# A change to a kernel

A Trainium2 kernel in raw Bass for eight cores. Each change is traced through the code before it is run; then its result is given, and at the end why.

## The reference

~~~python
import jax, jax.numpy as jnp
from jax import lax
import numpy as np
D_MODEL = 2048
BATCH = 2
SEQ = 4096
DEPTH = 1
CHUNK = 64
SGU_BLOCK = 128
D_SGU = D_MODEL // 2
SGU_HEADS = 8
SGU_HEAD_DIM = D_SGU // SGU_HEADS
D_POOL = D_MODEL // 2
POOL_WINDOWS = (2, 4, 8, 16)
POOL_GROUPS = len(POOL_WINDOWS)
POOL_GROUP_DIM = D_POOL // POOL_GROUPS
D_FF = -(-8 * D_MODEL // (3 * 256)) * 256
D_IN = 2 * D_SGU + D_POOL + 2 * D_MODEL
EPS = 1e-6
kernel_name = "hybrid_sgu_pool_gated_block"
def rms_norm(x, g):
    xf = x.astype(jnp.float32)
    y = xf * lax.rsqrt(jnp.mean(xf * xf, axis=-1, keepdims=True) + EPS)
    return (y * g.astype(jnp.float32)).astype(x.dtype)
def layer_norm(x, g, b):
    xf = x.astype(jnp.float32)
    mu = jnp.mean(xf, axis=-1, keepdims=True)
    xc = xf - mu
    y = xc * lax.rsqrt(jnp.mean(xc * xc, axis=-1, keepdims=True) + EPS)
    return (y * g.astype(jnp.float32) + b.astype(jnp.float32)).astype(x.dtype)
def sgu_mixer(u, v, ln_g, ln_b, w_s, b_s):
    bsz, s, _ = v.shape
    nb = s // SGU_BLOCK
    v = layer_norm(v, ln_g, ln_b)
    idx = jnp.arange(SGU_BLOCK)
    mask = (idx[:, None] // CHUNK) >= (idx[None, :] // CHUNK)
    w = jnp.where(mask[None], w_s, 0)
    vb = v.reshape(bsz, nb, SGU_BLOCK, SGU_HEADS, SGU_HEAD_DIM)
    mixed = jnp.einsum('hij,bnjhd->bnihd', w, vb) + b_s.T[None, None, :, :, None]
    return u * mixed.reshape(bsz, s, D_SGU)
def pool_mixer(p, w_pool, scale):
    bsz, s, _ = p.shape
    pf = p.astype(jnp.float32)
    c = jnp.cumsum(pf, axis=1)
    count = jnp.arange(1, s + 1, dtype=jnp.float32)
    means = []
    for gi, w in enumerate(POOL_WINDOWS):
        cg = c[..., gi * POOL_GROUP_DIM:(gi + 1) * POOL_GROUP_DIM]
        lag = jnp.pad(cg[:, :s - w], ((0, 0), (w, 0), (0, 0)))
        means.append((cg - lag) / jnp.minimum(count, w)[None, :, None])
    pooled = (jnp.concatenate(means, axis=-1) - pf).astype(p.dtype)
    pooled = pooled.reshape(bsz, s, POOL_GROUPS, POOL_GROUP_DIM)
    y = jnp.einsum('bsgc,gcd->bsgd', pooled, w_pool).reshape(bsz, s, D_POOL)
    return y * scale
def setup_inputs(seed: int = 0) -> dict:
    key = jax.random.key(seed)
    ks = jax.random.split(key, 20)
    f32 = jnp.float32
    def nrm(k, shape, fan_in):
        return jax.random.normal(k, shape, f32) * (fan_in ** -0.5)
    def gain(k, shape):
        return 1.0 + 0.02 * jax.random.normal(k, shape, f32)
    L = DEPTH
    return {
        "x": jax.random.normal(ks[0], (BATCH, SEQ, D_MODEL), f32),
        "norm1_pre": gain(ks[1], (L, D_MODEL)),
        "w_in": nrm(ks[2], (L, D_MODEL, D_IN), D_MODEL),
        "v_ln_g": gain(ks[3], (L, D_SGU)),
        "v_ln_b": 0.02 * jax.random.normal(ks[4], (L, D_SGU), f32),
        "sgu_w": nrm(ks[5], (L, SGU_HEADS, SGU_BLOCK, SGU_BLOCK), SGU_BLOCK),
        "sgu_b": gain(ks[6], (L, SGU_HEADS, SGU_BLOCK)),
        "pool_w": nrm(ks[7], (L, POOL_GROUPS, POOL_GROUP_DIM, POOL_GROUP_DIM), POOL_GROUP_DIM),
        "pool_scale": gain(ks[8], (L, D_POOL)),
        "w_a_out": nrm(ks[9], (L, D_SGU, D_MODEL), D_SGU),
        "w_b_out": nrm(ks[10], (L, D_POOL, D_MODEL), D_POOL),
        "w_mix_out": nrm(ks[11], (L, D_MODEL, D_MODEL), D_MODEL),
        "norm1_post": gain(ks[12], (L, D_MODEL)),
        "norm2_pre": gain(ks[13], (L, D_MODEL)),
        "w_ffn_gate": nrm(ks[14], (L, D_MODEL, D_FF), D_MODEL),
        "w_ffn_up": nrm(ks[15], (L, D_MODEL, D_FF), D_MODEL),
        "w_ffn_down": nrm(ks[16], (L, D_FF, D_MODEL), D_FF),
        "norm2_post": gain(ks[17], (L, D_MODEL)),
    }
def reference(x, norm1_pre, w_in, v_ln_g, v_ln_b, sgu_w, sgu_b, pool_w, pool_scale,
              w_a_out, w_b_out, w_mix_out, norm1_post, norm2_pre, w_ffn_gate,
              w_ffn_up, w_ffn_down, norm2_post):
    s1 = D_SGU
    s2 = 2 * D_SGU
    s3 = s2 + D_POOL
    s4 = s3 + D_MODEL
    for l in range(DEPTH):
        h = rms_norm(x, norm1_pre[l])
        z = jnp.einsum('bsd,de->bse', h, w_in[l])
        uv = jax.nn.gelu(z[..., :s2], approximate=False)
        u, v = uv[..., :s1], uv[..., s1:]
        p = z[..., s2:s3]
        gate_a = jax.nn.sigmoid(z[..., s3:s4])
        gate_b = jax.nn.sigmoid(z[..., s4:])
        y_a = sgu_mixer(u, v, v_ln_g[l], v_ln_b[l], sgu_w[l], sgu_b[l])
        y_b = pool_mixer(p, pool_w[l], pool_scale[l])
        merged = (gate_a * jnp.einsum('bsc,cd->bsd', y_a, w_a_out[l])
                  + gate_b * jnp.einsum('bsc,cd->bsd', y_b, w_b_out[l]))
        mix_out = jnp.einsum('bsd,de->bse', merged, w_mix_out[l])
        x = x + rms_norm(mix_out, norm1_post[l])
        h = rms_norm(x, norm2_pre[l])
        hid = (jax.nn.silu(jnp.einsum('bsd,df->bsf', h, w_ffn_gate[l]))
               * jnp.einsum('bsd,df->bsf', h, w_ffn_up[l]))
        ffn_out = jnp.einsum('bsf,fd->bsd', hid, w_ffn_down[l])
        x = x + rms_norm(ffn_out, norm2_post[l])
    return x
~~~

## The kernel

This version passes the check below. Parts that the changes do not touch are left out, as marked.

~~~python
import contextlib
import numpy as np
import ml_dtypes
import concourse.bass as bass
import concourse.mybir as mybir
from concourse.bass_utils import run_bass_kernel_spmd
F32 = mybir.dt.float32
BF16 = mybir.dt.bfloat16
U8 = mybir.dt.uint8
AF = mybir.ActivationFunctionType
ALU = mybir.AluOpType
ESZ = {F32: 4, BF16: 2, U8: 1}
D = 2048
DS = 1024
DFF = 5632
NFC = DFF // 128
EPS = 1e-6
NCORES = 8
TOK = 1024
HT = 512
HALO = 16
ARENA_BYTES = 212736
GRAN = 256
class Op:
    __slots__ = ("eng", "fn", "R", "W", "dma", "group", "deps", "signal", "sem", "sigval", "key", "after", "idx")
    def __init__(self, eng, fn, R, W, dma, group):
        self.eng, self.fn, self.R, self.W, self.dma, self.group = eng, fn, R, W, dma, group
        self.deps = []
        self.signal = False
        self.sem = None
        self.sigval = 0
        self.key = None
        self.after = []
        self.idx = -1
class Sched:
    def __init__(self, nc):
        self.nc = nc
        self.ops = []
# ... lines 39 to 54 left out
        for st, cnt in dims:
            span += (cnt - 1) * abs(st)
        lo = off * es
        hi = (off + span) * es
# ... lines 59 to 66 left out
        for st, cnt in outer:
# ... lines 68 to 79 left out
    def add(self, eng, fn, reads=(), writes=(), dma=False, group=None, after=()):
        R, W = [], []
        for x in reads:
            R.extend(self.res(x))
        for x in writes:
            W.extend(self.res(x))
        op = Op(eng, fn, R, W, dma, group)
        if dma:
            op.key = group if group is not None else ("k", eng) + tuple(W[0])
        op.after = list(after)
        op.idx = len(self.ops)
        self.ops.append(op)
        return op
# ... lines 93 to 134 left out
    def emit(self, sems_ctx):
# ... lines 136 to 152 left out
        for op in self.ops:
            if op.dma and op.group is not None:
                op.sigval = group_total[op.sem]
        semh = {}
# ... lines 157 to 160 left out
        for op in self.ops:
            per_eng.setdefault(op.eng, []).append(op)
        def run(engname, e):
            waited = {}
            for op in per_eng.get(engname, []):
                need = {}
                for d in op.deps:
                    dop = self.ops[d]
                    if need.get(dop.sem, 0) < dop.sigval:
                        need[dop.sem] = dop.sigval
                for s, v in need.items():
                    if waited.get(s, 0) < v:
                        e.wait_ge(semh[s], v)
                        waited[s] = v
                if op.fn is None:
                    continue
                ins = op.fn(e)
                if op.signal:
                    ins.then_inc(semh[op.sem], 16 if op.dma else 1)
        return run
K = 1024
def build_program():
    nc = bass.Bass("TRN2", target_bir_lowering=False)
    def din(name, shape, dt=F32):
        return nc.dram_tensor(name, list(shape), dt, kind="ExternalInput").ap()
    x_ext = din("x_ext", [TOK, D])
    w_v = din("w_v", [2, 128, 16, 512])
    w_u = din("w_u", [8, 128, 16, 128])
    xT = din("xT", [16, 128, HALO + TOK])
    w_pA = din("w_pA", [16, 128, 512])
    w_pB = din("w_pB", [4, 128, 16, 128])
    w_gab = din("w_gab", [16, 128, 48, 128])
    w_pool = din("w_pool", [128, 4, 2, 256])
    w_mix = din("w_mix", [4, 128, 16, 512])
    w_gu = din("w_gu", [NFC, 128, 32, 128])
    w_dn = din("w_dn", [4, 11, 128, 4, 512])
    sgwT_d = din("sgwT", [128, 8, 128])
    sgub_d = din("sgub", [128, 8, 128])
    gp1_d = din("gp1", [128, D])
    gp2_d = din("gp2", [128, D])
    g2_d = din("g2", [128, D])
    tab_d = din("tab", [128, 128])
    ident_d = din("ident", [128, 128], BF16)
    out_d = nc.dram_tensor("out", [TOK, D], F32, kind="ExternalOutput").ap()
    x1_d = [nc.dram_tensor(f"x1_{t}", [128, D], F32, kind="Internal").ap() for t in range(8)]
    with contextlib.ExitStack() as es:
        arena_t = es.enter_context(nc.sbuf_tensor("arena", [128, ARENA_BYTES], U8))
        psum_t = es.enter_context(nc.psum_tensor("psum", [128, 8, 512], F32))
        S = Sched(nc)
        def at(off, nbytes, dtype, pattern=None, **kw):
            off, nbytes = int(off), int(nbytes)
            assert 0 <= off and off + nbytes <= ARENA_BYTES, (off, nbytes)
            v = arena_t[:, off:off + nbytes].bitcast(dtype)
            return v.rearrange(pattern, **kw) if pattern else v
        class Region:
            def __init__(self, lo, hi):
                self.ptr, self.hi = int(lo), int(hi)
            def take(self, nbytes, dtype, pattern=None, **kw):
                off = (self.ptr + GRAN - 1) // GRAN * GRAN
                self.ptr = off + nbytes
                assert self.ptr <= self.hi, (self.ptr, self.hi)
                return at(off, nbytes, dtype, pattern, **kw)
        def PS(b):
            return psum_t[:, b, :]
        def PSB(b):
            return psum_t[:, b, :].bitcast(BF16)
        bank_ctr = [0]
        def nb():
            b = bank_ctr[0]
            bank_ctr[0] = (b + 1) % 8
            return b
# ... lines 232 to 238 left out
        S.fine = (1024, 2048)
        stat = at(1024, 1024, F32)
        stat_ctr = [0]
        def st(n):
            o = stat_ctr[0]
            stat_ctr[0] = o + n
            assert stat_ctr[0] <= 256
            return stat[:, o:o + n]
        def dma(eng, out, in_, group=None, after=()):
            return S.add(eng, lambda e, o=out, i=in_: e.dma_start(out=o, in_=i),
                         reads=[in_], writes=[out], dma=True, group=group, after=after)
        def wavefront(stages, items):
            n, m = len(items), len(stages)
            for step in range(n + m - 1):
                for j in reversed(range(m)):
                    i = step - j
                    if 0 <= i < n:
                        stages[j](items[i])
        def rstd_ops(ssq, rs, P):
            S.add("dve", lambda e: e.tensor_scalar(out=rs[0:P, :], in0=ssq[0:P, :], scalar1=1.0 / D,
                                                   scalar2=EPS, op0=ALU.mult, op1=ALU.add),
                  reads=[ssq], writes=[rs])
            S.add("act", lambda e: e.activation(out=rs[0:P, :], in_=rs[0:P, :], func=AF.Sqrt),
                  reads=[rs], writes=[rs])
            S.add("dve", lambda e: e.reciprocal(out=rs[0:P, :], in_=rs[0:P, :]), reads=[rs], writes=[rs])
        mergedT = at(2 * K, 32 * K, BF16, "p (t k n) -> p t k n", t=8, k=16)
        hT = at(98 * K, 32 * K, BF16, "p (k n) -> p k n", k=16)
        hTh = at(130 * K, 512, BF16, "p (k n) -> p k n", k=16)
        yAT = at(130 * K + 512, 16 * K, BF16, "p (k n) -> p k n", k=8)
        ybT = at(146 * K + 512, 16 * K, BF16, "p (k n) -> p k n", k=8)
        pooledT = at(34 * K, 16 * K, BF16, "p (k n) -> p k n", k=8)
        v_ln = at(50 * K, 16 * K, BF16, "p (t d) -> p t d", t=8)
        Wv = at(66 * K, 32 * K, BF16, "p (c k n) -> p c k n", c=2, k=16)
        sgwT = at(200 * K, 2 * K, BF16, "p (h i) -> p h i", h=8)
        wpool = at(202 * K, 4 * K, BF16, "p (g k n) -> p g k n", g=4, k=2)
        wmix = [at(o * K, 16 * K, BF16, "p (k n) -> p k n", k=16) for o in (34, 50, 170.5, 186.5)]
        gp1 = at(90 * K, 8 * K, F32)
        h2T = at(98 * K, 32 * K, BF16, "p (k n) -> p k n", k=16)
        hid = [at(o * K, 44 * K, BF16, "p (t f n) -> p t f n", t=4, f=NFC) for o in (34, 130)]
        gu_ring = [at((2 + 8 * i) * K, 8 * K, BF16, "p (k n) -> p k n", k=32) for i in range(4)]
        dn_ring = [at(o * K, 4 * K, BF16, "p (k n) -> p k n", k=4)
                   for o in (174, 178, 182, 186, 190, 194, 198, 78, 82, 86, 90, 94)]
        rstd_bc = at(162.5 * K, 4 * K, F32)
        def stage_A():
            L = HALO + TOK
            XS = 4352
            xs = [at(130.5 * K + i * XS, L * 4, F32) for i in range(16)]
            sq = [at(50 * K + i * XS, L * 4, F32) for i in range(2)]
            acc = at(50 * K + 2 * XS, L * 4, F32)
            pj = [at(130.5 * K + i * XS, L * 4, F32) for i in range(7)]
            wA = [at((18 + i) * K, K, BF16) for i in range(16)]
            ringA = [at((2 + 4 * i) * K, 4 * K, BF16, "p (k n) -> p k n", k=16) for i in range(4)]
            sA = at(18 * K, L * 4, F32)
            sB = at(18 * K + XS, L * 4, F32)
            R = Region(170.5 * K, 199 * K)
            vgo = R.ptr
            vg = [R.take(DS * 4, F32) for _ in range(4)]
            ug = [R.take(HT * 4, F32) for _ in range(2)]
            tmpA = [R.take(HT * 4, F32) for _ in range(2)]
            sgub = R.take(8 * 128 * 4, F32, "p (h i) -> p h i", h=8)
            t16 = R.take(HALO * 4, F32)
            rsh = R.take(HALO * 4, F32)
            diag = [at(vgo + i * 512, 512, F32) for i in range(9)]
            R = Region(206.5 * K, 207.5 * K)
            ones = R.take(512, F32)
            identf = R.take(512, F32)
            onesb = at(207.5 * K, 256, BF16)
            rcol = st(9)
            loads = []
            for kc in range(16):
                loads.append(dma("sp", xs[kc], xT[kc]))
            dma("act", tab, tab_d)
            dma("act", ident, ident_d)
            for kc in range(16):
                dma("pool", wA[kc], w_pA[kc], after=[loads[kc - 6]] if kc >= 6 else [])
            for i in range(4):
                dma("pool", ringA[i], w_pB[i], after=[loads[13 if i == 0 else 14]])
            for ct in range(2):
                dma("pool", Wv[:, ct], w_v[ct], after=[loads[15]])
            dma("pool", wpool, w_pool)
            dma("pool", sgwT, sgwT_d)
            S.add("dve", lambda e: e.memset(ones, 1.0), reads=[], writes=[ones])
            S.add("dve", lambda e: e.memset(onesb, 1.0), reads=[], writes=[onesb])
            ra = [0]
            def wtile(src):
                slot = ringA[ra[0] % 4]
                ra[0] += 1
                dma("pool", slot, src)
                return slot
            def halo_mm(bh, j, lhs):
                def mmph(e):
                    ins = None
                    for kc in range(16):
                        ins = e.matmul(PS(bh)[:, j * HALO:(j + 1) * HALO], lhsT=lhs(kc), rhs=hTh[:, kc, :],
                                       start=(kc == 0), stop=(kc == 15))
                    return ins
                return mmph
            def p_evac(c, banks, bh, j):
                p_ = pj[slot_of[c]]
                for hf in range(2):
                    dstp = p_[:, HALO + hf * HT: HALO + (hf + 1) * HT]
                    S.add("act", lambda e, b1=banks[hf], d=dstp: e.activation(out=d, in_=PS(b1), func=AF.Copy),
                          reads=[PS(banks[hf])], writes=[dstp])
                S.add("act", lambda e: e.activation(out=p_[:, 0:HALO], in_=PS(bh)[:, j * HALO:(j + 1) * HALO],
                                                    func=AF.Copy),
                      reads=[PS(bh)], writes=[p_[:, 0:HALO]])
# ... lines 345 to 397 left out
                    def mmp4(e, kc=kc, wk=wk, rhs=rhs, hf=hf):
                        ins = None
                        for j, c in enumerate((4, 5, 6, 7)):
                            ins = e.matmul(PS(banks4[c][hf]), lhsT=wk[:, j * 128:(j + 1) * 128], rhs=rhs,
                                           start=(kc == 0), stop=(kc == 15))
                        return ins
# ... lines 404 to 419 left out
            def p_half(c, hf):
                slot = ringA[c]
                b1 = nb()
                def mmp(e):
                    ins = None
                    for kc in range(16):
                        ins = e.matmul(PS(b1), lhsT=slot[:, kc, :], rhs=hT[:, kc, hf * HT:(hf + 1) * HT],
                                       start=(kc == 0), stop=(kc == 15))
                    return ins
                S.add("pe", mmp, reads=[slot, hT[:, :, hf * HT:(hf + 1) * HT]], writes=[PS(b1)])
                return b1
            def p_halo(c):
                slot = ringA[c]
                b2 = nb()
                S.add("pe", halo_mm(b2, 0, lambda kc: slot[:, kc, :]), reads=[slot, hTh], writes=[PS(b2)])
                return b2
            b00 = p_half(0, 0)
            bcol = nb()
            def mmcol(e):
                ins = None
                for t in range(9):
                    lo, n = (0, HALO) if t == 8 else (HALO + t * 128, 128)
                    ins = e.matmul(PS(bcol)[0:n, t:t + 1], lhsT=acc[:, lo:lo + n], rhs=ones[:, 0:1],
                                   start=True, stop=True)
                return ins
# ... lines 445 to 469 left out
            def mmbc(e):
                ins = None
                for t in range(8):
                    ins = e.matmul(PS(bb[t // 4])[:, (t % 4) * 128:(t % 4 + 1) * 128], lhsT=ones, rhs=diag[t],
                                   start=True, stop=True)
                return e.matmul(PS(bb[2])[:, 0:HALO], lhsT=ones[0:HALO, :], rhs=diag[8][0:HALO, 0:HALO],
                                start=True, stop=True)
# ... lines 477 to 497 left out
            pair = {}
            def v_stats(tb):
                if tb % 2 == 0:
                    pair["mv"], pair["rs"] = st(4), st(2)
# ... lines 502 to 504 left out
                    def mmv(e, ct=ct, b=b):
                        ins = None
                        for kc in range(16):
                            ins = e.matmul(PS(b), lhsT=hT[:, kc, tb * 128:(tb + 1) * 128],
                                           rhs=Wv[:, ct, kc, :], start=(kc == 0), stop=(kc == 15))
                        return ins
# ... lines 511 to 518 left out
                S.add("dve", lambda e: e.bn_aggr(out=o_, in_=bst), reads=[bst], writes=[o_])
            def v_norm(tb, mv, rs):
                S.add("dve", lambda e: e.tensor_scalar(out=rs, in0=mv[:, 1:4:2], scalar1=EPS, scalar2=None, op0=ALU.add),
                      reads=[mv], writes=[rs])
                S.add("act", lambda e: e.activation(out=rs, in_=rs, func=AF.Sqrt), reads=[rs], writes=[rs])
                S.add("dve", lambda e: e.reciprocal(out=rs, in_=rs), reads=[rs], writes=[rs])
                for t in (tb, tb + 1):
                    S.add("dve", lambda e, t=t: e.tensor_scalar(
                        out=v_ln[:, t, :], in0=vg[t % 4], scalar1=mv[:, 2 * (t - tb):2 * (t - tb) + 1],
                        scalar2=rs[:, t - tb:t - tb + 1], op0=ALU.subtract, op1=ALU.mult),
                        reads=[vg[t % 4], mv, rs], writes=[v_ln[:, t, :]])
# ... lines 530 to 551 left out
            v_norm(*prev)
            def u_mm(h, hf, slot):
                b1 = nb()
                def mmu(e):
                    ins = None
                    for kc in range(16):
                        ins = e.matmul(PS(b1), lhsT=slot[:, kc, :], rhs=hT[:, kc, hf * HT:(hf + 1) * HT],
                                       start=(kc == 0), stop=(kc == 15))
                    return ins
# ... lines 561 to 568 left out
                def mmx(e):
                    ins = None
                    for t in range(4):
                        ins = e.matmul(PS(b2)[:, t * 128:(t + 1) * 128],
                                       lhsT=v_ln[:, hf * 4 + t, h * 128:(h + 1) * 128], rhs=sgwT[:, h, :],
                                       start=True, stop=True)
                    return ins
# ... lines 576 to 602 left out
                    def mmb(e, m=m, g=g, b=b, hf=hf):
                        ins = None
                        for kc in range(2):
                            ins = e.matmul(PS(b), lhsT=wpool[:, g, kc, (m % 2) * 128:(m % 2 + 1) * 128],
                                           rhs=pooledT[:, 2 * g + kc, hf * HT:(hf + 1) * HT],
                                           start=(kc == 0), stop=(kc == 1))
                        return ins
# ... lines 610 to 620 left out
        def stage_B():
            sa = [at((166.5 + 2 * i) * K, HT * 4, F32) for i in range(2)]
            sb = [at((202.5 + 2 * i) * K, HT * 4, F32) for i in range(2)]
            units = [at((66 + 4 * i) * K, 4 * K, BF16, "p (k n) -> p k n", k=16) for i in range(6)]
            for d in range(16):
                w3 = [units[(3 * d + j) % 6] for j in range(3)]
                for j in range(3):
                    dma("pool", w3[j], w_gab[d][:, 16 * j:16 * (j + 1), :])
                if d in (2, 4, 6, 8):
                    dma("pool", wmix[d // 2 - 1], w_mix[d // 2 - 1])
                if d == 10:
                    dma("sp", gp1, gp1_d)
                for hf in range(2):
                    tk = slice(hf * HT, (hf + 1) * HT)
                    bs = [hf * 4 + i for i in range(4)]
                    srcs = [(0, 0, hT, 16), (1, 0, hT, 16), (2, 0, yAT, 8), (2, 8, ybT, 8)]
                    for (j, k0, act_, nk), b in zip(srcs, bs):
                        def mmg(e, w=w3[j], k0=k0, a=act_, nk=nk, b=b, tk=tk):
                            ins = None
                            for kc in range(nk):
                                ins = e.matmul(PS(b), lhsT=w[:, k0 + kc, :], rhs=a[:, kc, tk],
                                               start=(kc == 0), stop=(kc == nk - 1))
                            return ins
                        S.add("pe", mmg, reads=[w3[j], act_[:, :, tk]], writes=[PS(b)])
                    saj, sbj = sa[hf], sb[hf]
                    rb = rstd_bc[:, tk]
                    for b, o in ((bs[0], saj), (bs[1], sbj)):
                        S.add("dve", lambda e, b=b, o=o, rb=rb: e.tensor_tensor(out=o, in0=PS(b), in1=rb, op=ALU.mult),
                              reads=[PS(b), rb], writes=[o])
                        S.add("act", lambda e, o=o: e.activation(out=o, in_=o, func=AF.Sigmoid),
                              reads=[o], writes=[o])
                    S.add("dve", lambda e, b=bs[2], o=saj: e.tensor_tensor(out=o, in0=o, in1=PS(b), op=ALU.mult),
                          reads=[saj, PS(bs[2])], writes=[saj])
                    S.add("dve", lambda e, b=bs[3], o=sbj: e.tensor_tensor(out=o, in0=o, in1=PS(b), op=ALU.mult),
                          reads=[sbj, PS(bs[3])], writes=[sbj])
                    dstm = mergedT[:, hf * 4:(hf + 1) * 4, d, :]
                    S.add("dve", lambda e, a=saj, bb=sbj, dd=dstm: e.tensor_tensor(
                        out=dd, in0=a.rearrange("p (t n) -> p t n", t=4), in1=bb.rearrange("p (t n) -> p t n", t=4),
                        op=ALU.add),
                        reads=[saj, sbj], writes=[dstm])
        def stage_CD():
            xr = [at((130 + 8 * i) * K, 8 * K, F32) for i in range(3)]
            xnb = [at((154 + 4 * i) * K, 4 * K, BF16) for i in range(3)]
            mo = [at((66 + 8 * i) * K, 8 * K, F32) for i in range(3)]
            sg = [at((203 + 2 * i) * K, 2 * K, F32) for i in range(2)]
            items = [dict(tb=t, xs=xr[t % 3], xb=xnb[t % 3], mo=mo[(t + 1) % 3], parts=st(4),
                          ssq=st(1), rs=st(1), ssq2=st(1), rs2=st(1)) for t in range(8)]
            def x_load(t):
                if t < 8:
                    dma("sp", items[t]["xs"], x_ext[t * 128:(t + 1) * 128, :])
            g2r = [at(o * K, 4 * K, F32) for o in (166, 202.5)]
            x_load(0)
            for i in range(2):
                dma("sp", g2r[i], g2_d[:, i * 1024:(i + 1) * 1024])
            x_load(1)
            x_load(2)
            def c_mix(it):
                t = it["tb"]
                for et in range(4):
                    b = nb()
                    def mmc(e, b=b, et=et):
                        ins = None
                        for kc in range(16):
                            ins = e.matmul(PS(b), lhsT=mergedT[:, t, kc, :], rhs=wmix[et][:, kc, :],
                                           start=(kc == 0), stop=(kc == 15))
                        return ins
                    S.add("pe", mmc, reads=[wmix[et], mergedT[:, t]], writes=[PS(b)])
                    cols = slice(et * 512, (et + 1) * 512)
                    junk = it["xb"][:, cols]
                    part = it["parts"][:, et:et + 1]
                    S.add("act", lambda e, b=b, j=junk, p=part: e.activation(out=j, in_=PS(b), func=AF.Square,
                                                                             accum_out=p),
                          reads=[PS(b)], writes=[junk, part])
                    S.add("dve", lambda e, b=b, d=it["mo"][:, cols], g=gp1[:, cols]: e.tensor_tensor(
                        out=d, in0=PS(b), in1=g, op=ALU.mult),
                        reads=[PS(b), gp1[:, cols]], writes=[it["mo"][:, cols]])
            def c_chain(it):
                t = it["tb"]
                S.add("dve", lambda e: e.tensor_reduce(out=it["ssq"], in_=it["parts"],
                                                       axis=mybir.AxisListType.X, op=ALU.add),
                      reads=[it["parts"]], writes=[it["ssq"]])
                rstd_ops(it["ssq"], it["rs"], 128)
                S.add("dve", lambda e: e.scalar_tensor_tensor(out=it["xs"], in0=it["mo"], scalar=it["rs"],
                                                              in1=it["xs"], op0=ALU.mult, op1=ALU.add),
                      reads=[it["mo"], it["rs"], it["xs"]], writes=[it["xs"]])
                S.add("act", lambda e: e.activation(out=it["xb"], in_=it["xs"], func=AF.Square,
                                                    accum_out=it["ssq2"]),
                      reads=[it["xs"]], writes=[it["xb"], it["ssq2"]])
                dma("sp", x1_d[t], it["xs"])
                rstd_ops(it["ssq2"], it["rs2"], 128)
                for i in range(2):
                    c_ = slice(i * 1024, (i + 1) * 1024)
                    S.add("dve", lambda e, i=i, c_=c_: e.scalar_tensor_tensor(
                        out=it["xb"][:, c_], in0=it["xs"][:, c_], scalar=it["rs2"], in1=g2r[i],
                        op0=ALU.mult, op1=ALU.mult),
                        reads=[it["xs"][:, c_], it["rs2"], g2r[i]], writes=[it["xb"][:, c_]])
                dstT = h2T[:, :, t * 128:(t + 1) * 128]
                S.add("sp", lambda e: e.dma_start(out=dstT, in_=it["xb"], transpose=True),
                      reads=[it["xb"]], writes=[dstT], dma=True)
                x_load(t + 3)
            def gu_load(f):
                if f < NFC:
                    dma("pool", gu_ring[f % 4], w_gu[f])
            def d_mm(f, hf):
                slot = gu_ring[f % 4]
                b1, b2 = nb(), nb()
                tk = slice(hf * HT, (hf + 1) * HT)
                for b, k0 in ((b1, 0), (b2, 16)):
                    def mmd(e, b=b, k0=k0):
                        ins = None
                        for kc in range(16):
                            ins = e.matmul(PS(b), lhsT=slot[:, k0 + kc, :], rhs=h2T[:, kc, tk],
                                           start=(kc == 0), stop=(kc == 15))
                        return ins
                    S.add("pe", mmd, reads=[slot, h2T[:, :, tk]], writes=[PS(b)])
                sgj = sg[hf]
                S.add("act", lambda e: e.activation(out=sgj, in_=PS(b1), func=AF.Silu),
                      reads=[PS(b1)], writes=[sgj])
                dst = hid[hf][:, :, f, :]
                S.add("dve", lambda e: e.tensor_tensor(out=dst, in0=sgj.rearrange("p (t n) -> p t n", t=4),
                                                       in1=PS(b2).rearrange("p (t n) -> p t n", t=4), op=ALU.mult),
                      reads=[sgj, PS(b2)], writes=[dst])
            for t in range(8):
                c_mix(items[t])
                c_chain(items[t])
            for f in range(4):
                gu_load(f)
            d_mm(0, 0)
            d_mm(1, 0)
            d_mm(2, 0)
            d_mm(3, 0)
            for f in range(4):
                d_mm(f, 1)
                gu_load(f + 4)
            dn = 0
            for f in range(4, NFC):
                d_mm(f, 0)
                d_mm(f, 1)
                gu_load(f + 4)
                if f >= 20 and dn < 12:
                    dn_load(dn)
                    dn += 1
        def dn_load(i):
            if i < 44:
                dma("pool", dn_ring[i % 12], w_dn[i // 11, i % 11])
        def stage_E():
            fo = [at((2 + 6 * t) * K if t < 4 else (98 + 6 * (t - 4)) * K, 6 * K, F32) for t in range(8)]
            gp2 = at(122 * K, 8 * K, F32)
            f3 = [at((203 + 2 * i) * K, 2 * K, F32) for i in range(2)]
            junk = at(202 * K, K, BF16)
            x1 = [at(26 * K, 8 * K, F32)]
            x1 += [at((34 + 11 * t) * K if t < 4 else (130 + 11 * (t - 4)) * K, 8 * K, F32) for t in range(7)]
            parts = [st(4) for _ in range(7)] + [st(5)]
            dma("sp", gp2, gp2_d)
            dma("sp", x1[0], x1_d[0])
            def e_pass(et, tbs, release):
                banks = {t: nb() for t in tbs}
                for fg in range(11):
                    slot = dn_ring[(et * 11 + fg) % 12]
                    def mme(e, slot=slot, fg=fg):
                        ins = None
                        for fl in range(4):
                            fc = fg * 4 + fl
                            for t in tbs:
                                ins = e.matmul(PS(banks[t]), lhsT=hid[t // 4][:, t % 4, fc, :], rhs=slot[:, fl, :],
                                               start=(fc == 0), stop=(fc == NFC - 1))
                        return ins
                    S.add("pe", mme, reads=[slot] + [hid[t // 4][:, t % 4, fg * 4:(fg + 1) * 4, :] for t in tbs],
                          writes=[PS(banks[t]) for t in tbs])
                    if release:
                        dn_load(et * 11 + fg + 12)
                for t in tbs:
                    b = banks[t]
                    g_ = gp2[:, et * 512:(et + 1) * 512]
                    part = parts[t][:, et:et + 1]
                    dst = fo[t][:, et * 512:(et + 1) * 512] if et < 3 else f3[t % 2]
                    S.add("act", lambda e, b=b, p=part: e.activation(out=junk, in_=PS(b), func=AF.Square,
                                                                     accum_out=p),
                          reads=[PS(b)], writes=[junk, part])
                    S.add("dve", lambda e, b=b, d=dst, g_=g_: e.tensor_tensor(out=d, in0=PS(b), in1=g_, op=ALU.mult),
                          reads=[PS(b), g_], writes=[dst])
            def e_out(t):
                ssq, rs = st(1), st(1)
                S.add("dve", lambda e: e.tensor_reduce(out=ssq, in_=parts[t], axis=mybir.AxisListType.X, op=ALU.add),
                      reads=[parts[t]], writes=[ssq])
                rstd_ops(ssq, rs, 128)
                for s_, lo, hi in ((fo[t], 0, 1536), (f3[t % 2], 1536, 2048)):
                    x_ = x1[t][:, lo:hi]
                    S.add("dve", lambda e, s_=s_, x_=x_: e.scalar_tensor_tensor(out=x_, in0=s_, scalar=rs, in1=x_,
                                                                              op0=ALU.mult, op1=ALU.add),
                          reads=[s_, rs, x_], writes=[x_])
                S.add("sp", lambda e: e.dma_start(out=out_d[t * 128:(t + 1) * 128, :], in_=x1[t]),
                      reads=[x1[t]], writes=[("dram", "out", t)], dma=True)
            def e_last():
                t = 7
                halves = [nb(), nb()]
                for hc, b in enumerate(halves):
                    lo = 256 * hc
                    ps = PS(b)[:, 0:256]
                    for fg in range(11):
                        slot = dn_ring[(33 + fg) % 12]
                        def mme(e, slot=slot, fg=fg, lo=lo, ps=ps):
                            ins = None
                            for fl in range(4):
                                fc = fg * 4 + fl
                                ins = e.matmul(ps, lhsT=hid[1][:, 3, fc, :], rhs=slot[:, fl, lo:lo + 256],
                                               start=(fc == 0), stop=(fc == NFC - 1))
                            return ins
# ... lines 829 to 874 left out
        run = S.emit(lambda name: es.enter_context(nc.semaphore("s" + name)))
        with nc.Block() as block:
            @block.sync
            def _(e):
                run("sp", e)
            @block.gpsimd
            def _(e):
                run("pool", e)
            @block.tensor
            def _(e):
                run("pe", e)
            @block.scalar
            def _(e):
                run("act", e)
            @block.vector
            def _(e):
                run("dve", e)
    return nc
def _tile_cols(W, ncol):
    K, N = W.shape
    return np.ascontiguousarray(W.reshape(K // 128, 128, N // ncol, ncol).transpose(2, 1, 0, 3))
def prepare_inputs(x, norm1_pre, w_in, v_ln_g, v_ln_b, sgu_w, sgu_b, pool_w, pool_scale,
                   w_a_out, w_b_out, w_mix_out, norm1_post, norm2_pre, w_ffn_gate,
# ... lines 898 to 900 left out
    W_in = np.asarray(w_in, f32)[0]
    shared = {}
    shared["w_u"] = _tile_cols(W_in[:, 0:1024], 128)
    shared["w_v"] = _tile_cols(W_in[:, 1024:2048], 512)
    shared["w_pB"] = _tile_cols(W_in[:, 2048:2560], 128)
    shared["w_pA"] = np.ascontiguousarray(W_in[:, 2560:3072].reshape(16, 128, 512))
    ga = _tile_cols(W_in[:, 3072:5120], 128)
    gb = _tile_cols(W_in[:, 5120:7168], 128)
    wa = _tile_cols(np.asarray(w_a_out, f32)[0], 128)
    wb = _tile_cols(np.asarray(w_b_out, f32)[0], 128)
    shared["w_gab"] = np.ascontiguousarray(np.concatenate([ga, gb, wa, wb], axis=2))
    pw = np.asarray(pool_w, f32)[0]
    shared["w_pool"] = np.ascontiguousarray(pw.reshape(4, 2, 128, 256).transpose(2, 0, 1, 3))
    shared["w_mix"] = _tile_cols(np.asarray(w_mix_out, f32)[0], 512)
    wg = _tile_cols(np.asarray(w_ffn_gate, f32)[0], 128)
    wu = _tile_cols(np.asarray(w_ffn_up, f32)[0], 128)
    shared["w_gu"] = np.ascontiguousarray(np.concatenate([wg, wu], axis=2))
    wd = np.asarray(w_ffn_down, f32)[0]
    shared["w_dn"] = np.ascontiguousarray(wd.reshape(11, 4, 128, 4, 512).transpose(3, 0, 2, 1, 4))
    sw = np.asarray(sgu_w, f32)[0]
    shared["sgwT"] = np.ascontiguousarray(sw.transpose(2, 0, 1))
    shared["sgub"] = np.ascontiguousarray(np.broadcast_to(np.asarray(sgu_b, f32)[0][None], (128, 8, 128)))
    shared["gp1"] = np.ascontiguousarray(np.broadcast_to(np.asarray(norm1_post, f32)[0][None], (128, D)))
    shared["g2"] = np.ascontiguousarray(np.broadcast_to(np.asarray(norm2_pre, f32)[0][None], (128, D)))
    shared["gp2"] = np.ascontiguousarray(np.broadcast_to(np.asarray(norm2_post, f32)[0][None], (128, D)))
    tab = np.zeros((128, 128), f32)
    tab[:, 0:16] = np.asarray(norm1_pre, f32)[0].reshape(16, 128).T
    tab[:, 32:40] = np.asarray(pool_scale, f32)[0].reshape(8, 128).T
    tab[:, 40:48] = np.asarray(v_ln_g, f32)[0].reshape(8, 128).T
    tab[:, 48:56] = np.asarray(v_ln_b, f32)[0].reshape(8, 128).T
    shared["ident"] = np.eye(128, dtype=f32).astype(ml_dtypes.bfloat16)
    inv_std = np.zeros((4, 16), f32)
    inv_first = np.zeros((4, 16), f32)
# ... lines 934 to 938 left out
    S = x.shape[1]
    cores_per_b = S // TOK
    for c in range(NCORES):
# ... lines 942 to 945 left out
        if q > 0:
            xe[:HALO] = x[b, t0 - HALO:t0]
        m = dict(shared)
        m["x_ext"] = np.ascontiguousarray(x[b, t0:t0 + TOK])
        m["xT"] = np.ascontiguousarray(xe.T.reshape(16, 128, HALO + TOK))
        iv = inv_first if q == 0 else inv_std
        m["tab"] = tab.copy()
        m["tab"][:, 64:128] = iv.reshape(1, 64)
        in_maps.append(m)
    return in_maps
_CACHE = {}
def kernel(**inputs):
    in_maps = prepare_inputs(**inputs)
    if "nc" not in _CACHE:
        _CACHE["nc"] = build_program()
    nc = _CACHE["nc"]
    res = run_bass_kernel_spmd(nc, in_maps, core_ids=list(range(NCORES)))
    x = inputs["x"]
    B, S, _ = x.shape
# ... lines 965 to 971 left out
~~~

## The check

Each version is built for the chip and then run in the instruction-level simulator with its race detector on. The run must end, and the outputs must be finite and agree with the reference within bounds. A version can fail by a data race, a semaphore race, a deadlock, NaN or inf, wrong values, a read of memory that it has not written, or a refusal by the build. The simulator fills memory that was never written with NaN and refuses most reads of bytes that still belong to an earlier tile.

## Change 1, to the kernel above

~~~diff
--- before.py
+++ after.py
@@ -192,7 +192,8 @@
     w_gab = din("w_gab", [16, 128, 48, 128])
     w_pool = din("w_pool", [128, 4, 2, 256])
     w_mix = din("w_mix", [4, 128, 16, 512])
-    w_gu = din("w_gu", [NFC, 128, 32, 128])
+    w_gp = din("w_gp", [(NFC - 2) // 2, 2, 128, 2, 2, 1024])
+    w_gc = din("w_gc", [2, 128, 32, 128])
     w_dn = din("w_dn", [4, 11, 128, 4, 512])
     sgwT_d = din("sgwT", [128, 8, 128])
     sgub_d = din("sgub", [128, 8, 128])
@@ -273,11 +274,18 @@
         wpool = at(202 * K, 4 * K, BF16, "p (g k n) -> p g k n", g=4, k=2)
         wmix = [at(o * K, 16 * K, BF16, "p (k n) -> p k n", k=16) for o in (34, 50, 170.5, 186.5)]
         gp1 = at(90 * K, 8 * K, F32)
-        h2T = at(98 * K, 32 * K, BF16, "p (k n) -> p k n", k=16)
+        h2q = [[at((98 + 16 * kh + 8 * th) * K, 8 * K, BF16, "p (k n) -> p k n", k=8) for th in range(2)]
+               for kh in range(2)]
         hid = [at(o * K, 44 * K, BF16, "p (t f n) -> p t f n", t=4, f=NFC) for o in (34, 130)]
-        gu_ring = [at((2 + 8 * i) * K, 8 * K, BF16, "p (k n) -> p k n", k=32) for i in range(4)]
+        clw = [at((2 + 8 * i) * K, 8 * K, BF16, "p (k n) -> p k n", k=32) for i in range(2)]
+        raw = [at(o * K, 8 * K, BF16, "p (f h m) -> p f h m", f=2, h=2) for o in (82, 26, 18)]
+        wS52 = [at(o * K, 4 * K, BF16, "p (f m) -> p f m", f=2) for o in (90, 198)]
+        wS1 = [at(o * K, 2 * K, BF16) for o in (94, 202)]
+        wS6 = [at(o * K, 2 * K, BF16) for o in (96, 204)]
+        wS7 = [at(o * K, 2 * K, BF16) for o in (78, 80)]
+        hs = [at((174 + 8 * i) * K, 8 * K, BF16, "p (k n) -> p k n", k=8) for i in range(3)]
         dn_ring = [at(o * K, 4 * K, BF16, "p (k n) -> p k n", k=4)
-                   for o in (174, 178, 182, 186, 190, 194, 198, 78, 82, 86, 90, 94)]
+                   for o in (82, 86, 26, 30, 90, 94, 78, 174, 178, 182, 186, 190)]
         rstd_bc = at(162.5 * K, 4 * K, F32)
         def stage_A():
             L = HALO + TOK
@@ -660,15 +668,15 @@
                         reads=[saj, sbj], writes=[dstm])
         def stage_CD():
             xr = [at((130 + 8 * i) * K, 8 * K, F32) for i in range(3)]
-            xnb = [at((154 + 4 * i) * K, 4 * K, BF16) for i in range(3)]
-            mo = [at((66 + 8 * i) * K, 8 * K, F32) for i in range(3)]
-            sg = [at((203 + 2 * i) * K, 2 * K, F32) for i in range(2)]
-            items = [dict(tb=t, xs=xr[t % 3], xb=xnb[t % 3], mo=mo[(t + 1) % 3], parts=st(4),
+            xnb = [at((154 + 4 * i) * K, 4 * K, BF16) for i in range(2)]
+            mo = [at((66 + 8 * i) * K, 8 * K, F32) for i in range(2)]
+            sg = [at((69 + 2 * i) * K, 2 * K, F32) for i in range(2)]
+            items = [dict(tb=t, xs=xr[t % 3], xb=xnb[t % 2], mo=mo[t % 2], parts=st(4),
                           ssq=st(1), rs=st(1), ssq2=st(1), rs2=st(1)) for t in range(8)]
             def x_load(t):
                 if t < 8:
                     dma("sp", items[t]["xs"], x_ext[t * 128:(t + 1) * 128, :])
-            g2r = [at(o * K, 4 * K, F32) for o in (166, 202.5)]
+            g2r = [at(o * K, 4 * K, F32) for o in (162, 166)]
             x_load(0)
             for i in range(2):
                 dma("sp", g2r[i], g2_d[:, i * 1024:(i + 1) * 1024])
@@ -714,52 +722,168 @@
                         out=it["xb"][:, c_], in0=it["xs"][:, c_], scalar=it["rs2"], in1=g2r[i],
                         op0=ALU.mult, op1=ALU.mult),
                         reads=[it["xs"][:, c_], it["rs2"], g2r[i]], writes=[it["xb"][:, c_]])
-                dstT = h2T[:, :, t * 128:(t + 1) * 128]
-                S.add("sp", lambda e: e.dma_start(out=dstT, in_=it["xb"], transpose=True),
-                      reads=[it["xb"]], writes=[dstT], dma=True)
+                for kh in range(2):
+                    dstT = h2q[kh][t // 4][:, :, (t % 4) * 128:(t % 4 + 1) * 128]
+                    src = it["xb"][:, kh * 1024:(kh + 1) * 1024]
+                    S.add("sp", lambda e, d=dstT, s_=src: e.dma_start(out=d, in_=s_, transpose=True),
+                          reads=[src], writes=[dstT], dma=True)
                 x_load(t + 3)
-            def gu_load(f):
-                if f < NFC:
-                    dma("pool", gu_ring[f % 4], w_gu[f])
-            def d_mm(f, hf):
-                slot = gu_ring[f % 4]
-                b1, b2 = nb(), nb()
-                tk = slice(hf * HT, (hf + 1) * HT)
+            NP = (NFC - 2) // 2
+            NM = 2 * NP
+            def raw_load(j):
+                if j < NM:
+                    S.add("pool", lambda e: e.dma_start(out=raw[j % 3], in_=w_gp[j // 2, j % 2]),
+                          reads=[w_gp], writes=[raw[j % 3]], dma=True)
+            held = []
+            last_use = {b: -1 for b in range(8)}
+            tick = [0]
+            def balloc():
+                b = min((x for x in range(8) if x not in held), key=lambda x: last_use[x])
+                held.append(b)
+                return b
+            def bfree(b):
+                held.remove(b)
+                tick[0] += 1
+                last_use[b] = tick[0]
+            def product(dst, a_, b_):
+                S.add("dve", lambda e: e.tensor_tensor(out=dst, in0=a_.rearrange("p (t n) -> p t n", t=4),
+                                                       in1=b_.rearrange("p (t n) -> p t n", t=4), op=ALU.mult),
+                      reads=[a_, b_], writes=[dst])
+            def d_classic(i, hf):
+                slot = clw[i]
+                f = NFC - 2 + i
+                b1, b2 = balloc(), balloc()
                 for b, k0 in ((b1, 0), (b2, 16)):
                     def mmd(e, b=b, k0=k0):
                         ins = None
                         for kc in range(16):
-                            ins = e.matmul(PS(b), lhsT=slot[:, k0 + kc, :], rhs=h2T[:, kc, tk],
+                            ins = e.matmul(PS(b), lhsT=slot[:, k0 + kc, :], rhs=h2q[kc // 8][hf][:, kc % 8, :],
                                            start=(kc == 0), stop=(kc == 15))
                         return ins
-                    S.add("pe", mmd, reads=[slot, h2T[:, :, tk]], writes=[PS(b)])
+                    S.add("pe", mmd, reads=[slot, h2q[0][hf], h2q[1][hf]], writes=[PS(b)])
                 sgj = sg[hf]
                 S.add("act", lambda e: e.activation(out=sgj, in_=PS(b1), func=AF.Silu),
                       reads=[PS(b1)], writes=[sgj])
-                dst = hid[hf][:, :, f, :]
-                S.add("dve", lambda e: e.tensor_tensor(out=dst, in0=sgj.rearrange("p (t n) -> p t n", t=4),
-                                                       in1=PS(b2).rearrange("p (t n) -> p t n", t=4), op=ALU.mult),
-                      reads=[sgj, PS(b2)], writes=[dst])
+                product(hid[hf][:, :, f, :], sgj, PS(b2))
+                bfree(b1)
+                bfree(b2)
+            h11, h12, h21, h22 = h2q[0][0], h2q[0][1], h2q[1][0], h2q[1][1]
+            def hsum(out, a_, b_, op, c0, c1):
+                o, x_, y_ = out[:, :, c0:c1], a_[:, :, c0:c1], b_[:, :, c0:c1]
+                S.add("dve", lambda e: e.tensor_tensor(out=o, in0=x_, in1=y_, op=op), reads=[x_, y_], writes=[o])
+            def wsums(j, part):
+                if j >= NM:
+                    return
+                r, q = raw[j % 3], j % 2
+                a11, a12, a21, a22 = r[:, 0, 0], r[:, 0, 1], r[:, 1, 0], r[:, 1, 1]
+                jobs = (((wS52[q], r[:, :, 0], r[:, :, 1], ALU.add), (wS1[q], a11, a22, ALU.add)),
+                        ((wS6[q], a21, a11, ALU.subtract), (wS7[q], a12, a22, ALU.subtract)))[part]
+                for o, x_, y_, op in jobs:
+                    S.add("dve", lambda e, o=o, x_=x_, y_=y_, op=op: e.tensor_tensor(out=o, in0=x_, in1=y_, op=op),
+                          reads=[x_, y_], writes=[o])
+            tmp = [[at((2 + 8 * q + 2 * i) * K, 2 * K, F32) for i in range(4)] for q in range(2)]
+            state = {}
+            def mm7(j, m, b, first):
+                r, q = raw[j % 3], j % 2
+                w_, x_ = {1: (wS1[q], hs[0]), 2: (wS52[q][:, 1], h11), 3: (r[:, 0, 0], hs[1]),
+                          4: (r[:, 1, 1], hs[2]), 5: (wS52[q][:, 0], h22), 6: (wS6[q], h12), 7: (wS7[q], h21)}[m]
+                def fn(e):
+                    ins = None
+                    for kc in range(8):
+                        ins = e.matmul(PS(b), lhsT=w_[:, kc * 128:(kc + 1) * 128], rhs=x_[:, kc, :],
+                                       start=first and kc == 0, stop=(kc == 7))
+                    return ins
+                S.add("pe", fn, reads=[w_, x_] + ([] if first else [PS(b)]), writes=[PS(b)])
+            def add2(out, ps, other, op):
+                S.add("dve", lambda e: e.tensor_tensor(out=out, in0=ps, in1=other, op=op),
+                      reads=[ps, other], writes=[out])
+            def copy2(out, ps):
+                S.add("act", lambda e: e.activation(out=out, in_=ps, func=AF.Copy), reads=[ps], writes=[out])
+            def outp(j, i, f_, hf):
+                q = j % 2
+                if q == 0:
+                    o = tmp[0][i]
+                    S.add("act", lambda e: e.activation(out=o, in_=o, func=AF.Silu), reads=[o], writes=[o])
+                else:
+                    product(hid[hf][:, :, 2 * (j // 2) + f_, :], tmp[0][i], tmp[1][i])
+            def m_start(j):
+                s2 = tmp[j % 2][0]
+                b2, b4 = balloc(), balloc()
+                mm7(j, 2, b2, True)
+                copy2(s2, PS(b2))
+                bfree(b2)
+                mm7(j, 4, b4, True)
+                state[j] = b4
+            def m_run(j):
+                s2, s5, t1, t2 = tmp[j % 2]
+                early = j in state
+                if not early:
+                    b2 = balloc()
+                    mm7(j, 2, b2, True)
+                    copy2(s2, PS(b2))
+                    bfree(b2)
+                b3 = balloc()
+                mm7(j, 3, b3, True)
+                add2(t2, PS(b3), s2, ALU.subtract)
+                wsums(j + 1, 0)
+                b5 = balloc()
+                mm7(j, 5, b5, True)
+                copy2(s5, PS(b5))
+                bfree(b5)
+                b1 = balloc()
+                mm7(j, 1, b1, True)
+                add2(t1, PS(b1), s5, ALU.subtract)
+                if early:
+                    b4 = state[j]
+                else:
+                    b4 = balloc()
+                    mm7(j, 4, b4, True)
+                    raw_load(j + 3)
+                add2(s2, PS(b4), s2, ALU.add)
+                add2(s5, PS(b3), s5, ALU.add)
+                bfree(b3)
+                outp(j, 0, 1, 0)
+                outp(j, 1, 0, 1)
+                mm7(j, 6, b1, False)
+                add2(t2, PS(b1), t2, ALU.add)
+                bfree(b1)
+                outp(j, 3, 1, 1)
+                wsums(j + 1, 1)
+                mm7(j, 7, b4, False)
+                add2(t1, PS(b4), t1, ALU.add)
+                bfree(b4)
+                outp(j, 2, 0, 0)
+            for i in range(2):
+                dma("pool", clw[i], w_gc[i])
+            raw_load(0)
+            raw_load(1)
             for t in range(8):
                 c_mix(items[t])
                 c_chain(items[t])
-            for f in range(4):
-                gu_load(f)
-            d_mm(0, 0)
-            d_mm(1, 0)
-            d_mm(2, 0)
-            d_mm(3, 0)
-            for f in range(4):
-                d_mm(f, 1)
-                gu_load(f + 4)
-            dn = 0
-            for f in range(4, NFC):
-                d_mm(f, 0)
-                d_mm(f, 1)
-                gu_load(f + 4)
-                if f >= 20 and dn < 12:
-                    dn_load(dn)
-                    dn += 1
+            hsum(hs[2], h21, h11, ALU.subtract, 0, 512)
+            for lo, hi in ((0, 384), (384, 512)):
+                hsum(hs[0], h11, h22, ALU.add, lo, hi)
+                hsum(hs[1], h12, h22, ALU.subtract, lo, hi)
+            d_classic(0, 0)
+            d_classic(1, 0)
+            wsums(0, 0)
+            m_start(0)
+            wsums(1, 0)
+            m_start(1)
+            d_classic(0, 1)
+            d_classic(1, 1)
+            hsum(h12, h11, h12, ALU.add, 0, 512)
+            hsum(h21, h21, h22, ALU.add, 0, 512)
+            wsums(0, 1)
+            raw_load(2)
+            m_run(0)
+            raw_load(3)
+            m_run(1)
+            raw_load(4)
+            for j in range(2, NM):
+                m_run(j)
+            for i in range(12):
+                dn_load(i)
         def dn_load(i):
             if i < 44:
                 dma("pool", dn_ring[i % 12], w_dn[i // 11, i % 11])
@@ -768,7 +892,7 @@
             gp2 = at(122 * K, 8 * K, F32)
             f3 = [at((203 + 2 * i) * K, 2 * K, F32) for i in range(2)]
             junk = at(202 * K, K, BF16)
-            x1 = [at(26 * K, 8 * K, F32)]
+            x1 = [at(194 * K, 8 * K, F32)]
             x1 += [at((34 + 11 * t) * K if t < 4 else (130 + 11 * (t - 4)) * K, 8 * K, F32) for t in range(7)]
             parts = [st(4) for _ in range(7)] + [st(5)]
             dma("sp", gp2, gp2_d)
@@ -914,7 +1038,9 @@
     shared["w_mix"] = _tile_cols(np.asarray(w_mix_out, f32)[0], 512)
     wg = _tile_cols(np.asarray(w_ffn_gate, f32)[0], 128)
     wu = _tile_cols(np.asarray(w_ffn_up, f32)[0], 128)
-    shared["w_gu"] = np.ascontiguousarray(np.concatenate([wg, wu], axis=2))
+    shared["w_gc"] = np.ascontiguousarray(np.concatenate([wg, wu], axis=2)[NFC - 2:])
+    gp = np.stack([wg[:NFC - 2], wu[:NFC - 2]], 1).reshape((NFC - 2) // 2, 2, 2, 128, 2048)
+    shared["w_gp"] = np.ascontiguousarray(gp.transpose(0, 2, 3, 1, 4)).reshape((NFC - 2) // 2, 2, 128, 2, 2, 1024)
     wd = np.asarray(w_ffn_down, f32)[0]
     shared["w_dn"] = np.ascontiguousarray(wd.reshape(11, 4, 128, 4, 512).transpose(3, 0, 2, 1, 4))
     sw = np.asarray(sgu_w, f32)[0]
~~~

### Trace

1. The diff, hunk by hunk.
 - `w_gu` becomes `w_gp` [21,2,128,2,2,1024] and `w_gc` [2,128,32,128].
 - `h2T` becomes four 8K quarters `h2q` at 98..130K. `gu_ring` gives way to `clw` (2..18K), `raw` (82, 26, 18K), `wS52`, `wS1`, `wS6`, `wS7` and `hs` (174..198K). `dn_ring` is moved.
 - In `stage_CD`, `xnb` and `mo` go to two slots, `sg` to 69..73K and `g2r` to 162..170K.
 - The transpose is split in two per token tile.
 - The gate/up loop becomes a seven-product scheme with a bank allocator. `tmp` sits at 2..18K. The loads of `clw` and `raw` 0 and 1 stand before the `c_mix` loop.
 - `x1[0]` moves to 194K, and the host packs `w_gc` and `w_gp`.

2. Is the host packing consistent? The stack of `wg` and `wu` is [42,2,128,16,128], reshaped to [21,2,2,128,2048], with axes pair, f in pair, gate/up, p, m. `transpose(0, 2, 3, 1, 4)` gives pair, gate/up, p, f, m, and 2048 splits into two K halves of 8x128. `raw[j % 3]` is 8K = 4096 bf16 = 2x2x1024, which matches `w_gp[j // 2, j % 2]`. The f32 to bf16 cast is issued from `pool`; the Trainium skill's DMA page puts a casting DMA on GpSimd. This closes.

3. Is the seven-product algebra right?
 - `wS52[q][:, 1]` is A21+A22 for product 2, and index 0 is A11+A12 for product 5. `hs` holds h11+h22, h12-h22 and h21-h11. `wS6` is A21-A11 and `wS7` is A12-A22.
 - In `m_run`, t2 = M3-M2, t1 = M1-M5, s2 = M4+M2 (f 1, hf 0) and s5 = M3+M5 (f 0, hf 1).
 - M6 is added onto bank b1, then t2 = M1+M6+M3-M2 (f 1, hf 1). M7 is added onto b4, then t1 = M4+M7+M1-M5 (f 0, hf 0). All four outputs are right.
 - The second group on b1 has `start=False`. Its bank was written by the first product, with the same columns and partitions, so the written-bits are set and on the chip it adds.

4. Operands of the new instructions: `add2` takes one PSUM and one SBUF input, `product` for `d_classic` takes SBUF and `PS(b2)`, and `hsum` and `wsums` are SBUF only. Each output to SBUF is on dve or act. No dve instruction has two PSUM inputs. `mm7` slices `w_[:, kc * 128:(kc + 1) * 128]`, 128x128 against 512 columns, one bank. Legal.

5. Bank allocator: at most b4 of two started trips, b3, b5 or b1 are held, five of eight, so `min` always has a candidate. No exhaustion.

6. Do the in-place sums spoil a later reader? `hsum(h12, h11, h12, ...)` and `hsum(h21, h21, h22, ...)` come after `d_classic(1, 1)`, the last reader of the plain h12 and h22 in classic form. `hs[1]` and `hs[2]` were built earlier. `mm7` 2 reads h11 and 5 reads h22, both unaltered. Closed.

7. Does loading `clw` before the `c_mix` loop hit live data? `mergedT = at(2 * K, 32 * K, ...)` with t=8 gives 4K per tile: t=0 at 2..6K, t=3 at 14..18K, t=6 at 26..30K, t=7 at 30..34K. The diff leaves it there. `clw[0]` is 2..10K, `clw[1]` 10..18K, and `raw[1]`, the slot of `raw_load(1)`, is 26..34K. All three are added to `S.ops` before `c_mix(items[0])`, which reads `mergedT[:, t]`. `per_eng` keeps list order. The body of `analyze` is left out, but the loads precede the reads in the list, so dependences taken in that order place the write first, and `c_mix` for tiles 0..3, 6 and 7 multiplies gate weights in place of merged activations. These are finite bf16 numbers, so this step alone gives wrong values. No printed line restores the tiles.

8. Do `tmp` and `clw` live at once? `tmp[q][i]` is at (2 + 8q + 2i)K. `tmp[0][0]` is 2..4K and `tmp[1][0]` is 10..12K. The order in the code is `d_classic(0, 0)`, `d_classic(1, 0)`, `wsums(0, 0)`, `m_start(0)`, `wsums(1, 0)`, `m_start(1)`, `d_classic(0, 1)`, `d_classic(1, 1)`. `m_start(0)` runs `copy2(s2, PS(b2))`, writing 512 fp32 per partition into 2..4K. `clw[0]` holds 32 chunks of 256 B, so chunks 0..7 are replaced. `m_start(1)` does the same to chunks 0..7 of `clw[1]`. Then `d_classic(0, 1)` reads `lhsT=slot[:, k0 + kc, :]` with k0=0, kc 0..15, that is, eight overwritten chunks. `clw` is loaded once only, so no reload stands between.

9. What does the matmul then see? Each fp32 value is two bf16 elements; the low half is the lower mantissa bits of an accumulated sum. Those bits are close to uniform, so about 1 in 256 has all eight exponent bits set, which is inf or NaN as bf16. In the low-half columns, one stationary column gathers 8 chunks x 128 partitions = 1024 such values, so about 4 are inf or NaN. Nearly every even column of the bank therefore becomes NaN or inf. Silu and the product carry it into `hid[1][:, :, 42, :]` and, through `clw[1]`, chunk 43. Every token tile 4..7 contracts over those rows in `mme`, so its whole output row turns non-finite. The wrong values of step 7 do not change this, since the intermediate sums stay finite with random low bits.

10. Could a race or stop come sooner? In list order the overwrite follows the reads of `d_classic(0, 0)` and precedes those of `d_classic(0, 1)`; all are declared in `reads` and `writes` with exact views, so they would be ordered, merely in a destructive order. The bytes were written, so no unwritten read arises. The reference cycle needed for a deadlock is absent, as dependences point backwards in the list.

11. Remaining places: `hs` 174..198K and `wS52[1]` 198..202K follow the last reader of `wmix[2]` and `wmix[3]` in the list. `sg` 69..73K follows `mo`. `x1[0]` 194..202K is clear of `dn_ring`, whose top is 194K. `dn_ring` 82, 86, 26 and 30K are loaded after the last `m_run`. These close.

12. Weighing: two clobbers are certain in list order. Step 7 gives finite wrong values, and step 8 puts NaN and inf into `hid` and the outputs of tiles 4..7. Non-finite numbers arise on the way and would be met before values are compared, so the forecast is NaN or inf.

Verdict before the run: it produces NaN or inf (chance of passing: 3 in 100).

### Result

The version produced NaN or inf.

~~~text
NonfiniteError: arena has 31 nan elements, 0.189208984375%
~~~

## Why change 1 failed

Another version passed the same check. Against the failing version (the hunks that bear on the fault; 2 others are left out):

~~~diff
--- before.py
+++ after.py
@@ -779,11 +779,13 @@
                 jobs = (((wS52[q], r[:, :, 0], r[:, :, 1], ALU.add), (wS1[q], a11, a22, ALU.add)),
                         ((wS6[q], a21, a11, ALU.subtract), (wS7[q], a12, a22, ALU.subtract)))[part]
                 for o, x_, y_, op in jobs:
-                    S.add("dve", lambda e, o=o, x_=x_, y_=y_, op=op: e.tensor_tensor(out=o, in0=x_, in1=y_, op=op),
+                    S.add("pool" if part else "dve", lambda e, o=o, x_=x_, y_=y_, op=op: e.tensor_tensor(out=o, in0=x_, in1=y_, op=op),
                           reads=[x_, y_], writes=[o])
             tmp = [[at((2 + 8 * q + 2 * i) * K, 2 * K, F32) for i in range(4)] for q in range(2)]
             state = {}
-            def mm7(j, m, b, first):
+            def tset(j):
+                return [at((73 + 2 * j) * K, 2 * K, F32)] + tmp[j][1:] if j < 2 else tmp[j % 2]
+            def mm7(j, m, b):
                 r, q = raw[j % 3], j % 2
                 w_, x_ = {1: (wS1[q], hs[0]), 2: (wS52[q][:, 1], h11), 3: (r[:, 0, 0], hs[1]),
                           4: (r[:, 1, 1], hs[2]), 5: (wS52[q][:, 0], h22), 6: (wS6[q], h12), 7: (wS7[q], h21)}[m]
@@ -802,64 +804,66 @@
             def outp(j, i, f_, hf):
                 q = j % 2
                 if q == 0:
-                    o = tmp[0][i]
+                    o = tset(j)[i]
                     S.add("act", lambda e: e.activation(out=o, in_=o, func=AF.Silu), reads=[o], writes=[o])
                 else:
-                    product(hid[hf][:, :, 2 * (j // 2) + f_, :], tmp[0][i], tmp[1][i])
+                    product(hid[hf][:, :, 2 * (j // 2) + f_, :], tset(j - 1)[i], tset(j)[i])
             def m_start(j):
-                s2 = tmp[j % 2][0]
+                s2 = tset(j)[0]
                 b2, b4 = balloc(), balloc()
-                mm7(j, 2, b2, True)
+                mm7(j, 2, b2)
                 copy2(s2, PS(b2))
                 bfree(b2)
-                mm7(j, 4, b4, True)
+                mm7(j, 4, b4)
                 state[j] = b4
             def m_run(j):
-                s2, s5, t1, t2 = tmp[j % 2]
+                s2, s5, t1, t2 = tset(j)
                 early = j in state
+                def prod(m):
+                    b = balloc()
+                    mm7(j, m, b)
+                    return b
                 if not early:
-                    b2 = balloc()
-                    mm7(j, 2, b2, True)
+                    b2 = prod(2)
                     copy2(s2, PS(b2))
                     bfree(b2)
-                b3 = balloc()
-                mm7(j, 3, b3, True)
+                b3 = prod(3)
                 add2(t2, PS(b3), s2, ALU.subtract)
-                wsums(j + 1, 0)
-                b5 = balloc()
-                mm7(j, 5, b5, True)
+                if j:
+                    wsums(j + 1, 0)
+                b5 = prod(5)
                 copy2(s5, PS(b5))
                 bfree(b5)
-                b1 = balloc()
-                mm7(j, 1, b1, True)
+                b1 = prod(1)
                 add2(t1, PS(b1), s5, ALU.subtract)
-                if early:
-                    b4 = state[j]
-                else:
-                    b4 = balloc()
-                    mm7(j, 4, b4, True)
-                    raw_load(j + 3)
-                add2(s2, PS(b4), s2, ALU.add)
+                add2(t2, PS(b1), t2, ALU.add)
+                bfree(b1)
                 add2(s5, PS(b3), s5, ALU.add)
                 bfree(b3)
+                outp(j, 1, 0, 1)
+                b4 = state[j] if early else prod(4)
+                raw_load(j + 3)
+                add2(t1, PS(b4), t1, ALU.add)
+                add2(s2, PS(b4), s2, ALU.add)
+                bfree(b4)
                 outp(j, 0, 1, 0)
-                outp(j, 1, 0, 1)
-                mm7(j, 6, b1, False)
-                add2(t2, PS(b1), t2, ALU.add)
-                bfree(b1)
+                b6 = prod(6)
+                add2(t2, PS(b6), t2, ALU.add)
+                bfree(b6)
                 outp(j, 3, 1, 1)
                 wsums(j + 1, 1)
-                mm7(j, 7, b4, False)
-                add2(t1, PS(b4), t1, ALU.add)
-                bfree(b4)
+                b7 = prod(7)
+                add2(t1, PS(b7), t1, ALU.add)
+                bfree(b7)
                 outp(j, 2, 0, 0)
-            for i in range(2):
-                dma("pool", clw[i], w_gc[i])
-            raw_load(0)
-            raw_load(1)
             for t in range(8):
                 c_mix(items[t])
+                if t in (1, 3):
+                    dma("pool", clw[t // 2], w_gc[t // 2])
+                if t == 3:
+                    raw_load(0)
                 c_chain(items[t])
+            raw_load(1)
             hsum(hs[2], h21, h11, ALU.subtract, 0, 512)
             for lo, hi in ((0, 384), (384, 512)):
                 hsum(hs[0], h11, h22, ALU.add, lo, hi)
~~~

Rule: a slot's last reader must be listed before its next writer. The printed code settles this.

`tmp[0][0]` sits at 2..4K and `tmp[1][0]` at 10..12K, the first 2K of `clw[0]` and `clw[1]`. `m_start(0)` and `m_start(1)` run `copy2(s2, PS(b2))`, writing 512 fp32 there per partition. Only afterwards do `d_classic(0, 1)` and `d_classic(1, 1)` read `slot[:, k0 + kc, :]`, whose chunks kc 0..7 of the gate weights now hold fp32 bytes.

The message fits a stationary operand: 31 / 0.00189208984375 = 16384 = 128 x 128 elements. Half of these, 8192, are low halves of fp32 values; one in 256 has all exponent bits set, about 32 NaN or inf, against 31 NaN reported. The message names only `arena`, so the first such read in `d_classic(0, 1)` is likely the one.

The repair's `tset` moves element 0 for j < 2 to 73..75K and 75..77K, and `m_start` and `m_run` use it. The other `tmp` slots are first written in `m_run`, after all classic reads. That cures the overlap.

A chip would be harmed too (not run): the overwrite is ordered before the reads, so the matmul multiplies garbage weights.

The trace in hindsight. Step 8 decided it, and step 9's rate agrees with the 31 NaN.

Step 9 is false in "Nearly every even column of the bank": a stationary column becomes an output partition, so even partitions go non-finite.

Step 5 is false in "five of eight": two b4, b3, and b5 or b1 make four.

Step 7's second fault, `clw` and `raw_load(1)` loaded over `mergedT` before `c_mix`, is absent from the passing version, which loads `clw` after `c_mix` of tiles 1 and 3 and `raw[1]` after the loop. The message does not test it, since those weights are finite. Step 7's "gate weights" is too narrow: the second half of each `clw` slot, over tiles 1 and 3, holds up weights, and so does `raw[1]`, over tiles 6 and 7, which `raw_load(1)` fills from `w_gp[0, 1]`. Steps 7 and 10 lean on the unprinted `analyze` and `res`.

To carry over. When a scratch buffer is laid over a weight slot that is loaded once, list every reader of the slot and check that none comes after the first scratch write, above all when work is started early between two uses of that slot.
